# A change to a kernel

A Trainium2 kernel in raw Bass. Each change is traced through the code before it is run; then its result is given, and at the end why.

## The inputs

From the reference program:

~~~python
D_MODEL = 1024
BATCH = 1
SEQ = 256
DEPTH = 2
DEC_BATCH = 8
DEC_SEQ = 1
PAST_LEN = 2048
PAGE_SIZE = 128
N_LAYERS_A = (DEPTH + 1) // 2
N_LAYERS_B = DEPTH // 2
DN_HEADS = 8
DN_DK = 128
DN_DV = 128
DN_QK_W = DN_HEADS * DN_DK
DN_V_W = DN_HEADS * DN_DV
CONV_WIDTH = 4
CONV_CH = 2 * DN_QK_W + DN_V_W
CHUNK = 64
POOL_WINDOWS = (2, 4, 8, 16)
POOL_GROUPS = len(POOL_WINDOWS)
POOL_W = D_MODEL
POOL_GW = POOL_W // POOL_GROUPS
POOL_BUF = max(POOL_WINDOWS) - 1
N_MEM = 256
X_HEADS = 4
X_DH = 128
X_W = X_HEADS * X_DH
D_FF = 2816
N_EXPERTS = 8
TOP_K = 2
D_FF_EXPERT = 3584
A_IN_W = CONV_CH + DN_V_W + 2 * DN_HEADS + X_W
A_MIX_W = DN_V_W + X_W
B_IN_W = POOL_W + X_W
B_MIX_W = POOL_W + X_W
EPS = 1e-6
kernel_name = "hybrid_deltanet_pool_memxattn_decode_step"
_drawn_inputs = setup_inputs
def setup_inputs(seed: int = 0) -> dict:
    key = jax.random.key(seed)
    ks = iter(jax.random.split(key, 40))
    def nrm(shape, scale):
        return jax.random.normal(next(ks), shape, jnp.float32) * scale
    def gain(shape):
        return 1.0 + nrm(shape, 0.1)
    na, nb = N_LAYERS_A, N_LAYERS_B
    return {
        'x_prompt': nrm((BATCH, SEQ, D_MODEL), 1.0),
        'x_sample': nrm((DEC_BATCH, DEC_SEQ, D_MODEL), 1.0),
        'state_dn': nrm((na, DEC_BATCH, DN_HEADS, DN_DK, DN_DV), 0.1),
        'state_dn_conv': nrm((na, DEC_BATCH, CONV_WIDTH - 1, CONV_CH), 1.0),
        'state_pool': nrm((nb, DEC_BATCH, POOL_BUF, POOL_W), 1.0),
        'cache_mem_k': nrm((DEPTH, DEC_BATCH, N_MEM, X_HEADS, X_DH), 1.0),
        'cache_mem_v': nrm((DEPTH, DEC_BATCH, N_MEM, X_HEADS, X_DH), 1.0),
        'mem_prompt': nrm((BATCH, N_MEM, D_MODEL), 1.0),
        'a_norm1': gain((na, D_MODEL)),
        'a_w_in': nrm((na, D_MODEL, A_IN_W), D_MODEL ** -0.5),
        'a_conv_w': nrm((na, CONV_WIDTH, CONV_CH), CONV_WIDTH ** -0.5),
        'a_a_log': jnp.log(jax.random.uniform(next(ks), (na, DN_HEADS), jnp.float32, 1.0, 16.0)),
        'a_dt_bias': -4.0 + nrm((na, DN_HEADS), 0.5),
        'a_o_norm': gain((na, DN_DV)),
        'a_w_out': nrm((na, A_MIX_W, D_MODEL), A_MIX_W ** -0.5),
        'a_norm2': gain((na, D_MODEL)),
        'a_ffn_wi': nrm((na, D_MODEL, 2 * D_FF), D_MODEL ** -0.5),
        'a_ffn_wo': nrm((na, D_FF, D_MODEL), D_FF ** -0.5),
        'b_norm1': gain((nb, D_MODEL)),
        'b_w_in': nrm((nb, D_MODEL, B_IN_W), D_MODEL ** -0.5),
        'b_pool_w': nrm((nb, POOL_GROUPS, POOL_GW, POOL_GW), POOL_GW ** -0.5),
        'b_pool_scale': gain((nb, POOL_W)),
        'b_w_out': nrm((nb, B_MIX_W, D_MODEL), B_MIX_W ** -0.5),
        'b_norm2': gain((nb, D_MODEL)),
        'b_router': nrm((nb, D_MODEL, N_EXPERTS), D_MODEL ** -0.5),
        'b_moe_wi': nrm((nb, N_EXPERTS, D_MODEL, 2 * D_FF_EXPERT), D_MODEL ** -0.5),
        'b_moe_wo': nrm((nb, N_EXPERTS, D_FF_EXPERT, D_MODEL), D_FF_EXPERT ** -0.5),
        'm_norm': gain((DEPTH, D_MODEL)),
        'm_w_k': nrm((DEPTH, D_MODEL, X_W), D_MODEL ** -0.5),
        'm_w_v': nrm((DEPTH, D_MODEL, X_W), D_MODEL ** -0.5),
        'final_norm': gain((D_MODEL,)),
    }
def setup_inputs(seed=0):
    import zlib
    import numpy as np
    out = dict(_drawn_inputs(seed))
    spreads = {}
    factors = {}
    for name, (base, spread) in spreads.items():
        noise = np.random.default_rng([zlib.crc32(name.encode()), seed]).standard_normal(out[name].shape)
        drawn = base * np.exp(spread * noise) if base else spread * noise
        out[name] = __import__('jax').numpy.asarray(drawn.astype(out[name].dtype))
    for name, factor in factors.items():
        out[name] = (out[name] * factor).astype(out[name].dtype)
    return out
~~~

## The kernel

This version passes the check below. Parts that the changes do not touch are left out, as marked.

~~~python
from contextlib import ExitStack
import numpy as np
import concourse.bass as bass
from concourse import mybir
F32 = mybir.dt.float32
F32R = mybir.dt.float32r
I32 = mybir.dt.int32
ALU = mybir.AluOpType
ACT = mybir.ActivationFunctionType
AX = mybir.AxisListType.X
P = 128
D = 1024
KD = D // P
SEQ, NS = 256, 8
# ... lines 15 to 17 left out
CW = 4
CT = 24
PRE = CW - 1 + SEQ + CW * NS
ACTW = PRE - (CW - 1)
# ... lines 22 to 32 left out
SG, SL = 3, 32
C = SG * SL
ROUNDS = -(-T // C)
PW = 15
# ... lines 37 to 40 left out
DSET = 2
ARENA = DRAW * DCH + DSET * 2 * DCH
WREG = 28672
FQ = FE // 8
UCH = 4 * FQ
XCH = 2 * D
NUP, NDOWN = 4 * KD, KE // 2
PERX = NUP + NDOWN
RUP, RDOWN = WREG // UCH, WREG // XCH
RSTART = WREG // 2
assert RUP * UCH == WREG and RDOWN * XCH == WREG and NUP % RUP == 0 and NDOWN == RDOWN
# ... lines 52 to 57 stand in the diff
         ("a_out", 8, 12 * P, True), ("wi", 22, 2048, True),
         ("wo", 16, FT // 2 * P, True), ("b_in", 6, 2048, True), ("vc1", 1, 2048, False), ("b_out", 8, 12 * P, True)]
POOL_ORDER = [6, 7, 4, 5, 2, 3, 0, 1]
# ... lines 61 to 69 left out
DENSE = [(kind, i) for kind, n, _, _ in KINDS for i in range(n)]
ND = len(DENSE)
AT = {c: n for n, c in enumerate(DENSE)}
WIDTH = {kind: w for kind, _, w, _ in KINDS}
SPLIT = {kind: x for kind, _, _, x in KINDS}
HALVED = [n for n, (kind, _) in enumerate(DENSE) if SPLIT[kind]]
TURN = {n: q for q, n in enumerate(HALVED)}
# ... lines 77 to 89 left out
def build(nc, ins, outs):
    ctx = ExitStack()
    with ctx:
# ... lines 93 to 115 left out
        PP = [ctx.enter_context(nc.psum_tensor(f"PP{i}", [P, 1024], F32)) for i in range(4)]
        def bank(b):
            return PP[b // 2][:, (b % 2) * 512:(b % 2) * 512 + 512]
# ... lines 119 to 125 left out
        def cut(buf, at, n):
            return buf[:, at:at + n]
# ... lines 128 to 150 left out
        def gat_(name, off, n, dt=F32):
            return nc.alloc_sbuf_tensor_at(name, [P, n], dt, offset=gbase + 4 * off)
        gen = gat_("gen", 0, GEN)
# ... lines 154 to 196 left out
        DS = SC + 4096
        kq = cut(gen, DS, 128).rearrange("p (n c) -> p n c", c=2)
        v64 = cut(gen, DS + 128, 64)
        kqd = cut(gen, DS + 192, 64)
# ... lines 201 to 205 left out
        own16 = cut(gen, DS + 1728, 16)
# ... lines 207 to 216 left out
        pst = cut(ring, arena, 8 * 135)
        assert KD * PCOL == 3192 and 5240 + KD * NS * PW <= 6400 and 7552 + 2 * T <= SCN
        pfix = cut(small, 512, 128)
# ... lines 220 to 228 stand in the diff
        xrow = cut(gen, 13312, SG * 2 * P)
        hT = cut(gen, 3072, SG * KE * SL)
        home = [cut(hbuf, 0, D), cut(hbuf, D, D), cut(gen, 14400, D)]
        gfin = cut(gen, 15424, D)
        y1 = [cut(gen, D * t, D) for t in range(3)]
        y2 = [cut(gen, o, D) for o in (10240, 11264, 13312)]
        ysq = [cut(gen, o, D) for o in (4096, 5120, 7680)]
        yth, ytl = gat_("yth", 3072, D, F32R), gat_("ytl", 6656, D, F32R)
        esil = [cut(ubuf, FQ * i, FQ) for i in range(SG)]
        hslot = [cut(gen, 6656 + FQ * i, FQ) for i in range(SG)]
        spread = gat_("spread", 8704, 384, F32R)
        chosen = cut(gen, 9088, 3 * C)
# ... lines 241 to 274 left out
        chunk_loaded = [sem(f"chunk_loaded{i}") for i in range(RUP)]
        slot_loaded = [sem(f"slot_loaded{i}") for i in range(DRAW)]
        names = {}
        def s(name):
            if name not in names:
                names[name] = sem(name)
            return names[name]
# ... lines 282 to 293 left out
        def dense_high(a, n):
            x, q = arrived(a, n), TURN[n]
            if q >= DSET:
                name, count = read_by(HALVED[q - DSET])
                a.wait_ge(s(name), count)
            a.activation(halves(n)[0], x, ACT.Copy).then_inc(s("d_hi"), 1)
        def dense_low(v, n):
            v.wait_ge(s("d_hi"), TURN[n] + 1)
            high, low = halves(n)
            v.tensor_tensor(low, draw[n % DRAW][:, 0:WIDTH[DENSE[n][0]]], high.bitcast(F32), ALU.subtract)\
                .then_inc(s("d_lo"), 1)
        def up_of(c):
            return cut(ring, (RSTART + c % RUP * UCH) % WREG, UCH)
        def down_of(j):
# ... lines 308 to 319 stand in the diff
                for q in range(4):
                    n = 16 * r + 4 * q + g
                    sl = state[:, n * P:(n + 1) * P]
                    ins_ = v.scalar_tensor_tensor(out=sl, in0=sl, scalar=sgb[:, n:n + 1], in1=bank(4 + g)[:, q * P:(q + 1) * P],
                                                  op0=ALU.mult, op1=ALU.add)
                ins_.then_inc(s("state_new"), 1)
        @block.sync
        def _(sp):
            sp.dma_start(gains[:, :], ins["gains"]).then_inc(s("memory_loaded"), 16)
            for n, (kind, i) in enumerate(DENSE):
# ... lines 330 to 338 left out
                def cached(kind_, x, home_):
                    sp.dma_start(idle[home_], ins[kind_][x]).then_inc(chunk_loaded[4 + home_], 16)
# ... lines 341 to 369 left out
                if (kind, i) == ("b_in", 4):
                    sp.wait_ge(s("wo_mm"), 2 * KD)
                    for x in range(4):
                        sp.dma_start(cache_of(x), ins["kc1"][x]).then_inc(chunk_loaded[x], 16)
                if (kind, i) == ("b_out", 0):
                    for x in range(4):
                        sp.wait_ge(s("cache_mm"), 9 + x)
                        sp.dma_start(cache_of(x), ins["vc1"][x] if x else ins["pool"][0]).then_inc(chunk_loaded[x], 16)
                if n >= DRAW:
                    old = n - DRAW
                    name, count = ("d_lo", TURN[old] + 1) if SPLIT[DENSE[old][0]] else read_by(old)
                    sp.wait_ge(s(name), count)
                sp.dma_start(draw[n % DRAW][:, 0:WIDTH[kind]], ins[kind][i]).then_inc(slot_loaded[n % DRAW], 16)
            def load_up(e, c):
                sp.dma_start(up_of(c), ins["w_up"][bass.ds(e * NUP + c, 1)].rearrange("a p n -> p (a n)"))\
                    .then_inc(chunk_loaded[UP_SEM[c % RUP]], 16)
            def load_down(e, j):
                sp.dma_start(down_of(j), ins["w_down"][bass.ds(e * NDOWN + j, 1)].rearrange("a p n -> p (a n)"))\
                    .then_inc(chunk_loaded[j], 16)
# ... lines 389 to 411 left out
            sp.wait_ge(s("xt_tok"), 3)
# ... lines 413 to 437 left out
        def _(pool):
# ... lines 439 to 459 left out
            for i in range(NST + 1):
                pool.dma_start(step_rows[i].rearrange("p (j n) -> p j n", j=4), zrow[0:C].unsqueeze(1).to_broadcast([C, 4, 256]))\
# ... lines 462 to 469 left out
            pool.dma_start(poolbuf, ins["poolbuf"]).then_inc(s("poolbuf_loaded"), 16)
            pool.wait_ge(s("pool_state"), 2)
# ... lines 472 to 479 stand in the diff
            for t in range(3):
                n = P if t < 2 else NS
                for j in range(2):
                    pool.indirect_dma_start(rows, bass.IndirectOffsetOnAxis(place_i[0:n, 3 * j + t:3 * j + t + 1], 0),
                                            xtok[0:n, t, :], None).then_inc(s("rows_written"), 16)
            pool.wait_ge(s("y_out"), 1)
            pool.dma_start(step_rows[NST], yslot[0:C]).then_inc(s("y_stored"), 16)
# ... lines 487 to 489 left out
            with pool.Fori(0, last_step) as st:
                pool.wait_ge(s("xs_ready"), st + 1)
                following = step_rows[bass.ds(st + 1, 1)].rearrange("a (s p) n -> p (a s) n", s=SG)
                for q in range(4):
                    pool.dma_start(xrow[SL * q:SL * (q + 1)].rearrange("p (s c) -> p s c", s=SG), following[:, :, 2 * P * q:2 * P * (q + 1)])\
                        .then_inc(s("xrow_loaded"), 16)
                pool.wait_ge(s("y_out"), st + 2)
                pool.dma_start(step_rows[bass.ds(st, 1)].rearrange("a p n -> p (a n)"), yslot[0:C]).then_inc(s("y_stored"), 16)
# ... lines 498 to 506 left out
        def _(a):
            own = [0]
            def link(ins_):
                own[0] += 1
                ins_.then_inc(s("act_own"), 1)
# ... lines 512 to 514 left out
            def high(dst, src, n, tiles, ready):
                for k in tiles:
                    ready(k)
                    a.activation(dst[:, k * n:(k + 1) * n], src[:, k, :], ACT.Copy).then_inc(s("m_hi"), 1)
# ... lines 519 to 524 left out
            def memory_high(l):
                for k in range(KD):
                    g = (GM0, GM1)[l] + k
                    a.activation(memh[l][:, k * NM:(k + 1) * NM], memT[:, k, :], ACT.Copy, scale=gains[:, g:g + 1]).then_inc(s("m_hi"), 1)
            x = arrived(a, 0)
            a.activation(halves(0)[0][:, 0:DCH // 2], x[:, 0:DCH // 2], ACT.Copy).then_inc(s("m_hi"), 1)
            a.activation(halves(0)[0][:, DCH // 2:DCH], x[:, DCH // 2:DCH], ACT.Copy).then_inc(s("d_hi"), 1)
# ... lines 532 to 558 left out
            a.activation(gba[:, 0:2, :], bank(1)[:, 0:32].rearrange("p (t c) -> p t c", t=2), ACT.Copy).then_inc(s("gba_out"), 1)
            a.activation(gba[0:NS, 2, :], bank(1)[0:NS, 32:48], ACT.Copy).then_inc(s("gba_out"), 1)
# ... lines 561 to 568 left out
            def history(m0, m1):
                cb = convio[:, 0:576].rearrange("p (m b j) -> p m b j", m=CT, b=NS)
                for b in range(NS):
                    a.activation(smp[:, m0:m1, b, 0:CW - 1], cb[:, m0:m1, b, :], ACT.Copy).then_inc(s("conv_rows"), 1)
# ... lines 573 to 585 left out
            def prompt_turned(l, t, src):
                a.wait_ge(s("att_tr"), 3 * l + t + 1)
                a.activation(PrT[l].rearrange("p (n t c) -> p n t c", t=2, c=P)[:, :, t, :],
                             src[:, :].rearrange("p (n c) -> p n c", c=P), ACT.Copy).then_inc(s("att_pt"), 1)
# ... lines 590 to 593 left out
            def sample_weights(l, src):
                a.wait_ge(s("att_tr"), 3 * l + 3)
                a.activation(p_diag[l].rearrange("p (m f) -> p m f", m=MT * XH)[:, :, 0:NS * NS:NS + 1],
                             src[:, 0:MT * P].rearrange("p (m r) -> p m r", r=32)[:, :, 0:NS], ACT.Copy).then_inc(s("sat_in"), 1)
# ... lines 598 to 673 left out
            for lv in range(1, NLVL):
                for st in range(4):
                    a.wait_ge(s("dl_tt"), 4 * (lv - 1) + st + 1)
                    a.activation(half(Tb[st // 2], st % 2), bank(st), ACT.Copy).then_inc(s("dl_t"), 1)
                for st in range(4):
                    a.wait_ge(s("dl_xx"), 4 * (lv - 1) + st + 1)
                    a.activation(half(Xb[st // 2], st % 2), bank(st), ACT.Copy).then_inc(s("dl_x"), 1)
                if lv == 1:
                    a.wait_ge(s("sd_rows"), 2)
                    a.activation(urow, bank(6)[:, 0:P], ACT.Copy).then_inc(s("sd_row"), 1)
            def inverted(c):
                for g in range(2):
                    a.wait_ge(s("dl_uu"), 2 * c + g + 1)
                    a.activation(half(Tb[c], g), bank(2 * c + g), ACT.Copy).then_inc(s("dl_u"), 1)
# ... lines 688 to 699 left out
            a.activation(cat_h[:, H:H + XH, :], cat[:, H:H + XH, :], ACT.Copy).then_inc(s("m_hi"), 1)
            a.wait_ge(s("dl_o"), 1)
            a.activation(cat[:, 0:H, parts[0]], PP[3][:, :].rearrange("p (m c) -> p m c", m=H), ACT.Copy).then_inc(s("dl_cat"), 1)
# ... lines 703 to 707 left out
            a.activation(cat_h[:, 0:H, parts[0]], cat[:, 0:H, parts[0]], ACT.Copy).then_inc(s("m_hi"), 1)
# ... lines 709 to 711 left out
            a.activation(cat[:, 0:H, SEQ - P:SEQ], PP[2][:, :].rearrange("p (m c) -> p m c", m=H), ACT.Copy).then_inc(s("dl_cat"), 1)
# ... lines 713 to 716 left out
            for i in range(2):
                a.wait_ge(s("on_done"), 2 + i)
                a.activation(cat_h[:, 4 * i:4 * i + 4, parts[1]], cat[:, 4 * i:4 * i + 4, parts[1]], ACT.Copy).then_inc(s("m_hi"), 1)
            a.wait_ge(s("state_stored1"), 32)
            dense_high(a, AT["a_out", 1])
            def residual_norm(i, last, b):
                for t in range(KD):
# ... lines 724 to 726 left out
                    a.wait_ge(s("h_new"), (i - 2) * KD + t + 1)
# ... lines 728 to 735 left out
            for f in range(FT):
# ... lines 737 to 742 left out
                a.activation(hidh[:, f * T:(f + 1) * T], hidf[f % 2], ACT.Copy).then_inc(s("hid_hi"), 1)
# ... lines 744 to 764 left out
            a.activation(cat_hb[:, H:H + XH, 0:SEQ], PP[0][:, :].rearrange("p (m c) -> p m c", m=XH), ACT.Copy).then_inc(s("m_hi"), 1)
# ... lines 766 to 780 left out
            for t in range(KD - DSET):
                next_high(AT["b_out", t])
                if t == 4:
# ... lines 784 to 786 left out
                    a.activation(home[2][0:NS, 0:512], bank(5)[0:NS, :], ACT.Copy).then_inc(s("xt_out"), 1)
# ... lines 788 to 791 left out
            for t in range(2):
                token_square(t, 1, slice(512, D))
            token_square(2, 1, slice(0, 512)).then_inc(s("norm_sq"), 1)
# ... lines 795 to 809 stand in the diff
            last_step = a.value_load(nsteps_i[0:1, 1:2], min_val=E - 1, max_val=NST - 1)
            def expert(st, last):
                for b in range(2):
                    if b:
                        a.wait_ge(s("up_h"), st * (2 * SG) + SG)
                    a.wait_ge(s("w_used"), st * PERX + (16 * b + KD))
                    for g in range(SG):
                        a.activation(esil[g], bank(g)[:, 0:FQ], ACT.Silu).then_inc(s("up_sil"), 1)
                if last:
                    a.wait_ge(s("pos_mm"), 2)
                    a.activation(spread[0:C, :], bank(0)[0:C, 0:384], ACT.Copy).then_inc(s("xt_hi"), 1)
                    a.activation(yroot[:, 0:1], epsc[:, 0:1], ACT.Sqrt)
                    for g in range(2):
                        a.wait_ge(s("y_part"), st * 2 + (g + 3))
                        a.activation(yth[0:C, g * 512:(g + 1) * 512], yslot[0:C, g * 512:(g + 1) * 512], ACT.Copy)\
                            .then_inc(s("xt_hi"), 1)
            with a.Fori(0, last_step) as st:
                expert(st, False)
            expert(last_step, True)
            for t in range(3):
                n = P if t < 2 else NS
                a.wait_ge(s("y_sum"), 7 + t)
                link(a.activation(ysq[t][0:n, :], y1[t][0:n, :], ACT.Square, accum_out=ysum[0:n, t:t + 1]))
                a.activation(yroot[0:n, t:t + 1], ysum[0:n, t:t + 1], ACT.Sqrt, bias=epsc[0:n, 0:1], scale=1.0 / D)\
                    .then_inc(s("norm_rt"), 1)
        @block.vector
        def _(v):
            own = [0]
            def link(ins_):
                own[0] += 1
                ins_.then_inc(s("dve_own"), 1)
# ... lines 841 to 851 left out
            def add_squares(buf, i, n):
                for k in range(KD):
                    v.wait_ge(s("norm_sq"), i * KD + k + 1)
                    if k:
                        ins_ = v.tensor_tensor(buf[:, k * n:(k + 1) * n], buf[:, k * n:(k + 1) * n], buf[:, (k - 1) * n:k * n], ALU.add)
                        if k < KD - 1:
                            link(ins_)
                        else:
                            ins_.then_inc(s("norm_u"), 1)
# ... lines 861 to 887 left out
            v.tensor_tensor(halves(0)[1][:, DCH // 2:DCH], draw[0][:, DCH // 2:DCH], halves(0)[0][:, DCH // 2:DCH].bitcast(F32),
                            ALU.subtract).then_inc(s("d_lo"), 1)
# ... lines 890 to 974 left out
            def convolved(g):
# ... lines 976 to 980 left out
                for j in range(CW):
                    for m in range(2 * g, 2 * g + 2):
# ... lines 983 to 985 left out
                        ins_ = v.tensor_scalar(act[:, m, :], pre[:, m, 0:ACTW], tap, None, ALU.mult) if j == 0 else \
                            v.scalar_tensor_tensor(out=act[:, m, :], in0=pre[:, m, j:j + ACTW], scalar=tap,
                                                   in1=act[:, m, :], op0=ALU.mult, op1=ALU.add)
                        ins_.then_inc(s("conv_tap") if j < CW - 1 else s("conv_done"), 1)
# ... lines 990 to 1028 left out
            for b in range(NS):
                ins_ = v.tensor_copy(cio[:, :, 3 + 3 * b:6 + 3 * b], smp[:, :, b, 1:CW])
            ins_.then_inc(s("conv_state"), 1)
# ... lines 1032 to 1043 left out
            def sample_columns():
# ... lines 1045 to 1047 left out
                v.tensor_copy(kq[:, :, 0].rearrange("p (b x) -> p b x", x=H), cols64(8))
                v.tensor_copy(kq[:, :, 1].rearrange("p (b x) -> p b x", x=H), cols64(0))
                v.memset(kpad, 0.0)
                v.memset(upad, 0.0)
                v.reduce_sum(own16, ident.rearrange("p (g c) -> p c g", g=4)[:, 0:16, :], AX)
                link(v.tensor_copy(as_bx(v64), cols64(16)))
                v.wait_ge(s("diag_zero"), 3)
                for c in range(2):
# ... lines 1056 to 1062 stand in the diff
                if lv >= 2:
                    v.wait_ge(s("dl_xx"), 4 * (lv - 2) + 2 * c + 2)
                mask = consts[:, CLVL + lv * P:CLVL + (lv + 1) * P].unsqueeze(1).to_broadcast([P, H, P])
                v.tensor_tensor(heads(MLb[c]), heads(MTb[c]), mask, ALU.mult).then_inc(s("dl_ml"), 1)
            def first_level(c):
                level_mask(0, c)
                v.wait_ge(s("dl_ml"), c + 1)
                for g in range(2):
                    v.tensor_tensor(heads(Ub[c])[:, 4 * g:4 * g + 4, :], ident.unsqueeze(1).to_broadcast([P, 4, P]),
                                    heads(MLb[c])[:, 4 * g:4 * g + 4, :], ALU.subtract).then_inc(s("dl_um"), 1)
            def decay_mask(c):
                v.wait_ge(s("dl_grow"), c + 1)
                v.tensor_tensor(heads((MLb[0], Ub[1])[c]), heads(PP[2 * c][:, :]), neg.unsqueeze(1).to_broadcast([P, H, P]), ALU.add)\
# ... lines 1076 to 1118 left out
            def sample_rows():
# ... lines 1120 to 1124 left out
                link(v.tensor_tensor(u64, v64, t64, ALU.subtract))
# ... lines 1126 to 1130 left out
                v.tensor_tensor(cat[:, 0:H, SEQ:T].rearrange("p x b -> p b x"), as_bx(t64), as_bx(qku), ALU.add)\
                    .then_inc(s("sd_cat"), 1)
            def block(r):
                if r == 0:
                    v.wait_ge(s("sd_row"), 3)
# ... lines 1136 to 1142 stand in the diff
                if lv == 2:
                    block(0)
                if 2 <= lv < 5:
# ... lines 1146 to 1150 left out
                for st in range(4):
                    v.wait_ge(s("dl_du"), 4 * (lv - 1) + st + 1)
                    u_half = Ub[st // 2][:, st % 2 * 512:(st % 2 + 1) * 512]
                    v.tensor_tensor(u_half, u_half, bank(st), ALU.subtract).then_inc(s("dl_um"), 1)
# ... lines 1155 to 1175 left out
            v.tensor_tensor(Xb[1], vtok[1], Xb[1], ALU.subtract).then_inc(s("dl_r"), 1)
# ... lines 1177 to 1186 left out
            for i in range(2):
                ev = cat[:, 0:H, parts[1]].rearrange("p (r j) t -> p j r t", j=4)[:, 2 * i:2 * i + 2]
                rows_ = PP[2 + i][:, :].rearrange("p (j f) -> p j f", j=2)[:, :, 0:2 * tail_].rearrange("p j (r t) -> p j r t", r=2)
                ins_ = v.tensor_tensor(ev, ev, rows_, ALU.mult)
            ins_.then_inc(s("on_done"), 2)
# ... lines 1192 to 1196 left out
            v.tensor_tensor(Sb, Sb, PP[0][:, :], ALU.add).then_inc(s("S_done"), 1)
            dense_low(v, AT["a_out", 1])
            v.wait_ge(s("kv_S_stored"), 80)
            def residual(name, chunks, banks, i, g):
                for t in range(KD):
# ... lines 1202 to 1204 left out
                    v.tensor_tensor(h[:, t, :], h[:, t, :], bank(banks[t])[:, 0:T], ALU.add).then_inc(s("h_new"), 1)
# ... lines 1206 to 1209 left out
            def scaled(i, t, g):
# ... lines 1211 to 1216 left out
                if t:
                    ins_ = v.tensor_tensor(sq[:, t * T:(t + 1) * T], sq[:, t * T:(t + 1) * T], sq[:, (t - 1) * T:t * T], ALU.add)
                    if t < KD - 1:
                        link(ins_)
                    else:
                        ins_.then_inc(s("norm_u"), 1)
            residual("aout", 1, [2, 3, 4, 5, 6, 7, 0, 1], 2, GA2)
            inverse_root(2, rs, T)
            def hidden_low(f):
                v.wait_ge(s("hid_hi"), f + 1)
                sl = slice(f * T, (f + 1) * T)
                v.tensor_tensor(hidl[:, sl], hidf[f % 2], hidh[:, sl].bitcast(F32), ALU.subtract).then_inc(s("hid_lo"), 1)
# ... lines 1229 to 1261 left out
            for b in range(NS):
                ins_ = v.tensor_copy(psv[:, :, b, 0:PW], pbv[:, :, b, :])
# ... lines 1264 to 1276 left out
            def pool_less(n, m0, w, own_, frm):
# ... lines 1278 to 1288 left out
                v.tensor_tensor(out[:, :, 0:16], fx, own_[:, :, PW:PW + 16], ALU.subtract).then_inc(s("pool_d"), 1)
# ... lines 1290 to 1296 left out
            def pool_low(n):
                for q in range(2 * n, 2 * n + 2):
# ... lines 1299 to 1301 left out
                    v.scalar_tensor_tensor(out=cat_lb[:, m, :], in0=bank(POOL_BANK[q])[:, 0:T], scalar=gains[:, GPS + m:GPS + m + 1],
                                           in1=cat_hb[:, m, :].bitcast(F32), op0=ALU.mult, op1=ALU.subtract).then_inc(s("m_lo"), 1)
# ... lines 1304 to 1339 left out
            for b in range(NS):
                ins_ = v.tensor_copy(pstv[:, :, PW + PW * b:PW + PW * (b + 1)], psv[:, :, b, 1:PW + 1])
            ins_.then_inc(s("pool_state"), 1)
            v.memset(picked, 0.0)
            v.memset(tsum, 1.0).then_inc(s("zeroed"), 1)
            for t in range(KD):
                v.wait_ge(s("bout_mm"), t + 1)
                v.tensor_tensor(h[:, t, :], h[:, t, :], bank(OUT_BANK[t])[:, 0:T], ALU.add).then_inc(s("h_new"), 1)
# ... lines 1348 to 1365 left out
            v.tensor_tensor(tsum[:, 0:3], tsum[:, 0:3], tsum[:, 3:6], ALU.add).then_inc(s("norm_ss"), 1)
            v.wait_ge(s("norm_rt"), 5)
            link(v.reciprocal(tinv, troot))
            def token_rows(t):
                n = P if t < 2 else NS
                v.scalar_tensor_tensor(out=xtok[0:n, t, :], in0=PP[t][:, :] if t < 2 else home[2][0:n, :],
                                       scalar=tinv[0:n, t:t + 1], in1=grow2[0:n, :], op0=ALU.mult, op1=ALU.mult)\
                    .then_inc(s("xt_tok"), 1)
# ... lines 1374 to 1378 left out
            link(v.tensor_scalar(rr[6], sel, 1e4, -1e4, ALU.mult, ALU.add))
            link(v.tensor_tensor(posx, pos.rearrange("p (t e) -> p t e", t=3)[:, :, 0],
                                 rr[6].rearrange("p (t e) -> p t e", t=3)[:, :, 0], ALU.add))
            for t in range(3):
# ... lines 1383 to 1394 stand in the diff
            for r in range(1, ROUNDS):
                link(v.scalar_tensor_tensor(out=cnt8[:, 9:10], in0=cnt8[:, 8:9], scalar=float(r * C), in1=cnt8[:, 9:10],
# ... lines 1397 to 1406 stand in the diff
            v.tensor_tensor(rr[1].rearrange("p (t e) -> p t e", t=3), rr[1].rearrange("p (t e) -> p t e", t=3),
                            tinv.unsqueeze(2).to_broadcast([P, 3, E]), ALU.mult).then_inc(s("rt_sub"), 1)
# ... lines 1409 to 1411 left out
            link(v.tensor_tensor(by_token(far), by_token(pos), iota[:, 0:E].unsqueeze(1).to_broadcast([P, 3, E]), ALU.add))
            v.tensor_scalar(rr[6], pos, C - 0.5, float((E - 1) * C), ALU.is_gt, ALU.mult)
            v.tensor_scalar(rr[7], pos, 2 * C - 0.5, float((E - 1) * C), ALU.is_gt, ALU.mult)
            link(v.scalar_tensor_tensor(out=by_token(far), in0=iota[:, 0:E].unsqueeze(1).to_broadcast([P, 3, E]),
                                        scalar=float(C - 1), in1=by_token(far), op0=ALU.mult, op1=ALU.add))
            link(v.tensor_tensor(far, far, rr[6], ALU.add))
            link(v.tensor_tensor(far, far, rr[7], ALU.add))
# ... lines 1419 to 1437 left out
            def last_rows():
# ... lines 1439 to 1445 left out
                for t in range(3):
                    v.tensor_scalar(chosen[:, t * C:(t + 1) * C], iota[:, 0:C], row_late[:, t:t + 1], None, ALU.is_equal)\
                        .then_inc(s("disp"), 1)
            def collect(t, j):
# ... lines 1450 to 1455 left out
                v.scalar_tensor_tensor(out=y1[t][0:n, :], in0=(y1, y2)[j][t][0:n, :], scalar=share[0:n, 3 * j + t:3 * j + t + 1],
                                       in1=(home, y1)[j][t][0:n, :], op0=ALU.mult, op1=ALU.add).then_inc(s("y_sum"), 1)
            def rows_out(st, last):
                z1, z2 = bank(6), bank(7)
                for h in range(2):
                    v.tensor_copy(yslot[2 * SL:C, 512 * h:512 * (h + 1)], z2[64 * h:64 * h + SL, :]).then_inc(s("y_part"), 1)
                for h in range(2):
# ... lines 1463 to 1465 left out
                    ins_ = v.tensor_tensor(half, half, z2[64 * h + SL:64 * (h + 1), :], ALU.add)
                    if last:
                        ins_.then_inc(s("y_part"), 1)
                    elif h:
                        ins_.then_inc(s("y_out"), 1)
            def expert(st, last):
                for b in range(2):
# ... lines 1473 to 1476 left out
                    for g in range(SG):
                        v.wait_ge(s("up_sil"), st * (2 * SG) + (n0 + g + 1))
                        v.tensor_tensor(hslot[g], esil[g], bank(SG + g)[:, 0:FQ], ALU.mult).then_inc(s("up_h"), 1)
                    for g in range(SG):
                        v.wait_ge(s("up_h"), st * (2 * SG) + (n0 + g + 1))
                        at_ = g * KE * SL + b * FQ
                        ins_ = v.transpose(hT[:, at_:at_ + FQ], hslot[g])
                    ins_.then_inc(s("h_turned"), 1)
# ... lines 1485 to 1490 left out
                else:
                    v.wait_ge(s("xrow_loaded"), st * 64 + 64)
                    for g in range(SG):
                        ins_ = v.transpose(xs[:, g * 2 * P:(g + 1) * 2 * P], xrow[:, g * 2 * P:(g + 1) * 2 * P])
                    ins_.then_inc(s("xs_ready"), 1)
                v.wait_ge(s("w_used"), st * PERX + PERX)
                v.wait_ge(s("y_stored"), st * 16 + 16)
# ... lines 1498 to 1504 stand in the diff
            v.wait_ge(s("consts_loaded"), 80)
            with v.Fori(0, last_step) as st:
                expert(st, False)
            expert(last_step, True)
            def last_part(t, n):
                v.wait_ge(s("pos_mm"), t + 3)
                v.wait_ge(s("y_sum"), 4 + t)
                v.scalar_tensor_tensor(out=y1[t][0:n, :], in0=PP[t][0:n, :], scalar=share_last[0:n, t:t + 1],
                                       in1=y1[t][0:n, :], op0=ALU.mult, op1=ALU.add).then_inc(s("y_sum"), 1)
# ... lines 1514 to 1525 left out
        def _(t_):
# ... lines 1527 to 1758 left out
            brow(1, PP[2])
            pe.wait_ge(s("dl_pt"), 2)
            tokens(1, 16, PP[3])
# ... lines 1762 to 1768 stand in the diff
                mm = pe.matmul(bank(4)[32 * g:32 * g + 32, 0:P], kq_diag[:, 32 * n:32 * (n + 1)], state[:, n * P:(n + 1) * P],
                               start=(n < 4), stop=(n >= DBH - 4))
            mm.then_inc(s("sd_mm"), 1)
            pe.matmul(bank(5)[:, 0:64], ones[:, :], kqd, start=True, stop=True)
# ... lines 1773 to 1779 stand in the diff
                    if r:
                        pe.wait_ge(s("state_new"), 4 * (r - 1) + g + 1)
                    pe.matmul(bank(4 + g), krow[32 * g:32 * g + 32, :], ublk[r % 2][32 * g:32 * g + 32, :], start=True, stop=True)\
# ... lines 1783 to 1890 left out
            for f in range(FT):
# ... lines 1892 to 1896 left out
                for g in range(2):
                    if f == 0:
                        pe.wait_ge(s("h_new"), KD - 1 + g)
# ... lines 1900 to 1917 left out
            def b_tile(t):
# ... lines 1919 to 1921 left out
                elif t:
                    pe.wait_ge(s("h_new"), KD + t + 1)
                tile(bank(B_BANK[t])[:, 0:T], w, (t % 2) * P, (uh[2], ul[2]), T, square,
                     ready=(lambda i: base_b + i + 1) if t == 0 else None).then_inc(s("bin_mm"), 1)
            def in_ring(x, count):
                pe.wait_ge(chunk_loaded[x], 16 * count)
# ... lines 1928 to 1938 left out
            def routed(k):
                pe.wait_ge(s("h_new"), 2 * KD + max(k + 1, 2))
                if k == 4:
                    pe.wait_ge(s("xt_out"), 1)
# ... lines 1943 to 1948 left out
                if k == KD - 1:
                    pe.matmul(bank(4)[:, 0:3 * E], ones[:, :], pick[:, 0:1].to_broadcast([P, 3 * E]), start=False, stop=True)                        .then_inc(s("logits_mm"), 1)
# ... lines 1951 to 1990 left out
            for t in range(KD):
                w = weights(AT["b_out", t], 12)
                if t >= 4:
                    pe.wait_ge(s("h_new"), 2 * KD + t - 1)
# ... lines 1995 to 1999 left out
                    routed(t - 1)
            routed(KD - 1)
# ... lines 2002 to 2007 stand in the diff
                pe.matmul(pos[:, (j + 1) * E:4 * E].rearrange("p (n e) -> p n e", n=n), ones[:, :],
# ... lines 2009 to 2029 stand in the diff
                pe.wait_ge(chunk_loaded[i], st * (16 * LOADS[i]) + 16 * (EARLIER[i] + lap + 1))
            def expert(st, last):
                def up(c):
                    b, k = c // 16, c % KD
                    landed(st, UP_SEM[c % RUP], c // RUP)
                    w = up_of(c)
                    for g in range(SG):
                        for q in range(4):
                            at_ = (g * KD + k) * SL
                            mm = pe.matmul(bank((c // KD % 2) * SG + g)[SL * q:SL * (q + 1), 0:FQ], xs[:, at_:at_ + SL],
# ... lines 2040 to 2058 left out
                pe.wait_ge(s("xs_ready"), st + 1)
                for c in range(NUP):
                    if c == 16:
                        pe.wait_ge(s("up_sil"), st * (2 * SG) + SG)
                    if c == 24:
                        pe.wait_ge(s("up_h"), st * (2 * SG) + SG)
                    up(c)
                if last:
                    pe.wait_ge(s("disp"), 6)
                    pe.wait_ge(s("up_sil"), st * (2 * SG) + (SG + 1))
                    for t in range(3):
                        mm = pe.transpose(bank(0)[0:C, t * P:(t + 1) * P], chosen[:, t * C:(t + 1) * C], ident)
# ... lines 2071 to 2073 left out
                    if j in (0, NDOWN // 2):
                        pe.wait_ge(s("h_turned"), st * 2 + (1 if j == 0 else 2))
                    down(j)
# ... lines 2077 to 2087 stand in the diff
                                       start=(done == "xt_hi"), stop=(done == "xt_lo"))
                mm.then_inc(s("pos_mm"), 1)
def kernel(**inputs):
    import concourse.bacc as bacc
    from concourse.bass_utils import run_bass_kernel_spmd
    f = {k: np.asarray(v) for k, v in inputs.items()}
    def fm(x):
# ... lines 2095 to 2112 left out
    J, I = i[:, None], i[None, :]
# ... lines 2114 to 2164 left out
    S = o["S"].reshape(P, H, P).transpose(1, 0, 2)[None, None]
# ... lines 2166 to 2173 left out
~~~

## The check

Each version is built for the chip and then run in the instruction-level simulator with its race detector on. The run must end, and the outputs must be finite and agree with the reference within bounds. A version can fail by a data race, a semaphore race, a deadlock, NaN or inf, wrong values, a read of memory that it has not written, or a refusal by the build. The simulator fills memory that was never written with NaN and refuses most reads of bytes that still belong to an earlier tile.

## Change 1, to the kernel above

~~~diff
--- before.py
+++ after.py
@@ -52,6 +52,7 @@
 assert RSTART % UCH == 0 and RSTART % XCH == 0
 UP_SEM = [0, 1, 2, 3, 4, 5, 6, 14, 7, 8, 9, 10, 11, 12, 13, 15]
 LOADS = [3] * RDOWN + [2] * (RUP - RDOWN)
+GATHER_BANK = [4, 6, 7]
 EARLIER = [2, 2, 2, 2, 3, 3, 2] + [0] * 9
 NLVL = 7
 KINDS = [("mkv", 8, 2048, True), ("a_in", 18, 2048, True),
@@ -220,9 +221,7 @@
         xtok = cut(gen, 0, 3 * D).rearrange("p (t c) -> p t c", t=3)
         xs = cut(gen, 10240, SG * KD * SL)
         yslot = cut(gen, 12288, D)
-        disp = gat_("disp", 13312, 3 * C, F32R)
-        xth = gat_("xth", 3072, 3 * D, F32R)
-        xtl = gat_("xtl", 6656, 3 * D, F32R)
+        disp = cut(gen, 13312, 3 * C)
         grow2 = cut(gen, 15424, D)
         sqx = [[cut(ubuf, 0, 512), cut(ubuf, 512, 512)], [cut(ubuf, D, 512), cut(ubuf, D + 512, 512)],
                [cut(gen, 9728, 512), cut(gen, 16448, 512)]]
@@ -308,12 +307,6 @@
             return cut(ring, (RSTART + j * XCH) % WREG, XCH)
         def cache_of(x):
             return cut(ring, ARENA + x * 2048, 2048)
-        def by_quarters(t, n):
-            return xtok[0:n, t, :].rearrange("p (q k i) -> p k q i", q=4, k=KD)
-        def turned_view(x, t, n):
-            return x[0:n, t * D:(t + 1) * D].rearrange("p (k q i) -> p k q i", q=4, k=KD)
-        def gathered(out):
-            return out[:, :].rearrange("p (k n) -> p k n", n=P)[:, :, 0:C].rearrange("p k (s c) -> p s k c", s=SG)
         def new_state(v, r):
             for g in range(4):
                 v.wait_ge(s("sd_outer"), 4 * r + g + 1)
@@ -472,8 +465,7 @@
             store(outs["pool"], pst)
             pool.wait_ge(s("pm_mm"), KD)
             pool.wait_ge(s("bin_mm"), 12)
-            for x in (xth, xtl):
-                pool.memset(x[:, 2 * D:3 * D].bitcast(F32), 0.0).then_inc(s("rest_zero"), 1)
+            pool.memset(xtok[:, 2, :], 0.0).then_inc(s("rest_zero"), 1)
             pool.wait_ge(s("rows_zeroed"), 16 * (NST + 1))
             pool.wait_ge(s("xt_tok"), 3)
             pool.wait_ge(s("places"), 1)
@@ -795,15 +787,9 @@
             a.activation(home[2][0:NS, 512:D], bank(5)[0:NS, :], ACT.Copy).then_inc(s("xt_out"), 1)
             a.wait_ge(s("norm_ss"), 5)
             a.activation(troot, tsum[:, 0:3], ACT.Sqrt, bias=epsc[:, 0:1], scale=1.0 / D).then_inc(s("norm_rt"), 1)
-            a.wait_ge(s("rest_zero"), 2)
-            for t in range(3):
-                n = P if t < 2 else NS
+            for t in range(2):
                 a.wait_ge(s("xt_tok"), t + 1)
-                a.activation(turned_view(xth, t, n), by_quarters(t, n), ACT.Copy).then_inc(s("xt_hi"), 1)
-            for t in range(2):
                 a.activation(home[t], PP[t][:, :], ACT.Copy).then_inc(s("xt_out"), 1)
-            a.wait_ge(s("gat_mm"), 1)
-            a.activation(xs.rearrange("p (s k c) -> p s k c", s=SG, k=KD), gathered(PP[3]), ACT.Copy).then_inc(s("xt_out"), 1)
             a.wait_ge(s("rt_sub"), 2)
             a.activation(rr[1], rr[1], ACT.Exp).then_inc(s("gate_exp"), 1)
             a.wait_ge(s("steps_known"), 1)
@@ -1056,7 +1042,7 @@
                     for g in range(4):
                         v.tensor_copy(kq_diag[:, 32 * g + c:32 * g + c + 130 * 15 + 1:130], kq[:, g:DBH:4, c])
                 v.tensor_copy(padded(kpad), by_group(kq[:, :, 0]))
-                v.tensor_tensor(kqd, kq[:, :, 0], kq[:, :, 1], ALU.mult).then_inc(s("sd_cols"), 1)
+                v.tensor_tensor(kqd, kq[:, :, 0], kq[:, :, 1], ALU.mult).then_inc(s("sd_in"), 1)
             def level_mask(lv, c):
                 if lv == 1:
                     v.wait_ge(s("dl_um"), 2 * c + 2)
@@ -1136,7 +1122,7 @@
                 if r >= 2:
                     v.wait_ge(s("sd_outer"), 4 * (r - 1))
                 v.tensor_tensor(ublk[r % 2].rearrange("p (n c) -> p n c", c=P), urow.unsqueeze(1).to_broadcast([P, 4, P]),
-                                own16[:, 4 * r:4 * r + 4].unsqueeze(2).to_broadcast([P, 4, P]), ALU.mult).then_inc(s("sd_blk"), 1)
+                                own16[:, 4 * r:4 * r + 4].unsqueeze(2).to_broadcast([P, 4, P]), ALU.mult).then_inc(s("sd_in"), 1)
             for lv in range(1, NLVL):
                 if lv == 1:
                     sample_rows()
@@ -1383,12 +1369,8 @@
                 v.tensor_scalar(disp[:, t * C:(t + 1) * C], iota[:, 0:C], posx[:, t:t + 1], None, ALU.is_equal).then_inc(s("disp"), 1)
             token_rows(1)
             v.wait_ge(s("xt_out"), 2)
+            v.wait_ge(s("rest_zero"), 1)
             token_rows(2)
-            v.wait_ge(s("rest_zero"), 2)
-            for t in range(3):
-                n = P if t < 2 else NS
-                v.wait_ge(s("xt_hi"), t + 1)
-                v.tensor_tensor(turned_view(xtl, t, n), by_quarters(t, n), turned_view(xth, t, n).bitcast(F32), ALU.subtract).then_inc(s("xt_lo"), 1)
             v.tensor_copy(cnt8[:, 0:8], posb[:, 3 * E:4 * E])
             link(v.memset(cnt8[:, 9:10], 1.0))
             link(v.reduce_max(cnt8[:, 8:9], cnt8[:, 0:8], AX))
@@ -1397,10 +1379,10 @@
                                             op0=ALU.is_gt, op1=ALU.add))
             v.tensor_copy(nsteps_i[:, 0:1], cnt8[:, 9:10])
             v.tensor_scalar(nsteps_i[:, 1:2], cnt8[:, 9:10], float(E), -1.0, ALU.mult, ALU.add).then_inc(s("steps_known"), 1)
-            v.wait_ge(s("gat_mm"), 2)
-            v.wait_ge(s("xt_out"), 5)
-            xs4 = xs.rearrange("p (s k c) -> p s k c", s=SG, k=KD)
-            v.tensor_tensor(xs4, xs4, gathered(PP[2]), ALU.add).then_inc(s("xs_ready"), 1)
+            v.wait_ge(s("gat_mm"), 1)
+            for g in range(SG):
+                ins_ = v.transpose(xs[:, g * 2 * P:(g + 1) * 2 * P], bank(GATHER_BANK[g])[:, 0:2 * P])
+            ins_.then_inc(s("xs_ready"), 1)
             link(v.reduce_max(mx[:, 0:3], lg, AX))
             link(v.tensor_tensor(rr[1].rearrange("p (t e) -> p t e", t=3), lg, mx[:, 0:3].unsqueeze(2).to_broadcast([P, 3, E]),
                                  ALU.subtract))
@@ -1498,7 +1480,7 @@
                 rows_out(st, last)
                 if last:
                     for g in range(2):
-                        v.wait_ge(s("xt_hi"), g + 5)
+                        v.wait_ge(s("xt_hi"), g + 2)
                         v.tensor_tensor(ytl[0:C, g * 512:(g + 1) * 512], yslot[0:C, g * 512:(g + 1) * 512],
                                         yth[0:C, g * 512:(g + 1) * 512].bitcast(F32), ALU.subtract).then_inc(s("xt_lo"), 1)
             v.wait_ge(s("xt_out"), 4)
@@ -1762,7 +1744,7 @@
             pe.wait_ge(s("dl_kt"), 1)
             tokens(1, 8, PP[0])
             pe.wait_ge(s("dl_mt"), 4)
-            pe.wait_ge(s("sd_cols"), 1)
+            pe.wait_ge(s("sd_in"), 1)
             pe.wait_ge(s("state_loaded"), 64)
             for n in range(DBH):
                 g = n % 4
@@ -1773,7 +1755,7 @@
             pe.wait_ge(s("dl_vt"), 2)
             pe.transpose(bank(6)[:, 0:P], kpad, ident).then_inc(s("sd_rows"), 1)
             def outer(r):
-                pe.wait_ge(s("sd_blk"), r + 1)
+                pe.wait_ge(s("sd_in"), r + 2)
                 if r == 0:
                     pe.wait_ge(s("sd_cat"), 1)
                 for g in range(4):
@@ -2002,6 +1984,11 @@
             pos = bank(6)[:, 0:4 * E]
             pe.wait_ge(s("h_new"), 3 * KD)
             pe.matmul(pos, ones[:, :], pick[:, 0:1].to_broadcast([P, 4 * E]), start=True, stop=False)
+            pe.wait_ge(chunk_loaded[0], 16 * EARLIER[0] + 16)
+            def unread(count):
+                for _ in range(count):
+                    pe.matmul(bank(7), up_of(0)[:, 0:P], up_of(0)[:, 0:512], start=True, stop=True)
+            unread(2)
             pe.wait_ge(s("rt_sub"), 1)
             for j in range(2):
                 n = 3 - j
@@ -2009,21 +1996,17 @@
                           picked[:, j * E:(j + 1) * E].unsqueeze(1).to_broadcast([P, n, E]), start=False, stop=False)
             pe.matmul(pos[:, 3 * E:4 * E], ones[0:NS, :], picked[0:NS, 2 * E:3 * E], start=False, stop=False)
             pe.matmul(pos, stri, picked, start=False, stop=True).then_inc(s("pos_mm"), 1)
-            pe.wait_ge(s("h_new"), 3 * KD)
-            pe.wait_ge(s("xt_out"), 2)
-            pe.wait_ge(chunk_loaded[0], 16 * EARLIER[0] + 16)
-            for _ in range(4):
-                pe.matmul(bank(5), up_of(0)[:, 0:P], up_of(0)[:, 0:512], start=True, stop=True)
-            pe.wait_ge(s("disp"), 3)
-            pe.wait_ge(s("rest_zero"), 2)
-            for x, done, out in ((xth, "xt_hi", PP[3]), (xtl, "xt_lo", PP[2])):
-                pe.wait_ge(s(done), 3)
-                for k in range(KD):
-                    for t in range(3):
-                        mm = pe.matmul(out[:, k * P:k * P + C], x[:, t * D + k * P:t * D + (k + 1) * P], disp[:, t * C:(t + 1) * C], start=(t == 0), stop=(t == 2))
-                mm.then_inc(s("gat_mm"), 1)
+            unread(2)
+            pe.wait_ge(s("rest_zero"), 1)
+            for t in range(3):
+                pe.wait_ge(s("disp"), t + 1)
+                pe.wait_ge(s("xt_tok"), t + 1)
+                for g in range(SG):
+                    for q in range(4):
+                        mm = pe.matmul(bank(GATHER_BANK[g])[SL * q:SL * (q + 1), 0:2 * P], disp[:, t * C + g * SL:t * C + (g + 1) * SL],
+                                       xtok[:, t, 2 * P * q:2 * P * (q + 1)], start=(t == 0), stop=(t == 2))
+            mm.then_inc(s("gat_mm"), 1)
             pe.wait_ge(s("xt_out"), 4)
-            pe.wait_ge(s("xt_tok"), 2)
             pe.wait_ge(s("steps_known"), 1)
             last_step = pe.value_load(nsteps_i[0:1, 1:2], min_val=E - 1, max_val=NST - 1)
             def landed(st, i, lap):
@@ -2077,11 +2060,11 @@
             with pe.Fori(0, last_step) as st:
                 expert(st, False)
             expert(last_step, True)
-            pe.wait_ge(s("xt_hi"), 4)
+            pe.wait_ge(s("xt_hi"), 1)
             for t in range(3):
                 n = P if t < 2 else NS
                 for g in range(2):
-                    for x, done, had in ((yth, "xt_hi", 5), (ytl, "xt_lo", 4)):
+                    for x, done, had in ((yth, "xt_hi", 2), (ytl, "xt_lo", 1)):
                         if t == 0:
                             pe.wait_ge(s(done), g + had)
                         mm = pe.matmul(PP[t][0:n, g * 512:(g + 1) * 512], spread[0:C, t * P:t * P + n], x[0:C, g * 512:(g + 1) * 512],
~~~

### Trace

1. Hunks in order.
 - `GATHER_BANK = [4, 6, 7]` is added.
 - `disp` becomes F32 at gen 13312. `xth` and `xtl` go.
 - The three view helpers go.
 - Pool zeroes `xtok[:, 2, :]`, and `rest_zero` counts to 1 instead of 2.
 - ACT drops three `xt_hi` copies and one `xs` copy (the fifth `xt_out`).
 - `sd_cols` and `sd_blk` become `sd_in` on DVE and PE.
 - DVE waits for `rest_zero` before `token_rows(2)` and drops three `xt_lo` subtractions. It fills `xs` by three transposes from PSUM.
 - The tail counts of `xt_hi` and `xt_lo` shift.
 - PE moves its `unread` matmuls to bank 7 and earlier. The gather becomes 36 fp32 matmuls into banks 4, 6 and 7.

2. `sd_in`. DVE adds 1 at `kqd`, then 1 per `block(r)`, in program order. PE waits for 1, then for `r + 2`: 2 for r=0, 3 for r=1. Both increments come from one in-order engine, so value 1 can only be `kqd`. The two printed waits agree.

3. `xt_hi`. Increments now: `spread` 1, `yth` halves 2 and 3. DVE waits `g + 2` = 2, 3. PE waits 1, then `g + 2`. `xt_lo`: `ytl` gives 1 and 2, and PE waits `g + 1`. The pairs match. `xt_out`: two from `home[2]`, two from `home[t]`, total 4; PE and DVE wait for 4.

4. Gather shapes. `disp[:, t*96 + g*32 : +32]` gives K=128, M=32. `xtok[:, t, 256q:256q+256]` gives N=256, both F32. The output is partitions 32q..32q+31, columns 0..255 of one bank. That is 1 KiB per partition, inside a bank, and its start is a legal column tile.

5. Does one group's `start` clear another's bits? For fixed g the four q use four quadrants of one bank, and each g has its own bank. The Trainium skill's PSUM page puts the zero region at bank × written quadrants. At t=0 each of 12 regions is started once; t=1 and t=2 add. Groups stay open side by side in different regions, so nothing is lost.

6. Layout. The bank holds row 32q+c, column 32k+i = token in slot 32g+c, feature 256q+32k+i. A 32×32 block transpose gives `xs[32q+i, g*256+32k+c]`. `up` reads `(g*KD+k)*SL`, the same column, with partition 32q+i. The old `(q k i) -> k q i` view gave partition 32q+i of chunk k the feature 256q+32k+i. Equal. The in-loop path fills `xrow` with the same arrangement and transposes it the same way.

7. Is the transpose source legal? VectorE may read PSUM, one tensor input, fp32 aligned; the output is in SBUF. The PSUM page allows that, and the vector page's 32×32 rule gives 128×256 as whole blocks.

8. Rows of the third tile. DVE writes `xtok[0:8, 2, :]`; PE contracts over 128 partitions. Pool's memset covers rows 8..127. DVE waits `rest_zero` 1 before `token_rows(2)`, so the memset cannot erase rows 0..7. PE waits `rest_zero` 1 and `xt_tok` 3 at t=2. Every contracted byte is written and ordered.

9. Does the memset hit bytes still in use? It used to cover gen 5120..6143 and 8704..9727; it now covers 2048..3071, behind the unchanged waits `pool_state` 2, `pm_mm` 8 and `bin_mm` 12. Pool inputs and b_in operands are finished by then. b_out may still be running, and the placement of `cat_hb`, `cat_lb` and other gen tenants is left out. No printed line shows a live tenant there; this stays an open risk.

10. Bank 6 also holds `pos`. PE writes it at g=1 once `disp` 1 and `xt_tok` 1 are met, while DVE later executes `v.tensor_copy(cnt8[:, 0:8], posb[:, 3 * E:4 * E])`. Is `posb` that bank? In the passing version PE wrote `PP[3]`, whose first half is bank 6, after only `xt_hi` 3, `disp` 3 and `rest_zero` 2. DVE's `posb` read followed with no order against it, at columns 24..31 that the k=0 matmul overwrites. The detector would have reported it, so `posb` is not in bank 6. `pos` in `far` is not in bank 6 either: it was read even later, after the old gather. The build of `posx` comes before `disp` 1 on DVE.

11. Bank 4 holds logits. `lg` is read after the gather both before and after the change. The old gather overwrote bank 4 (`PP[2]`) and DVE waited `gat_mm` 2 first, so `lg` is a copy elsewhere. ACT's earlier PSUM reads precede `norm_rt` 5, which precedes `tinv` and `xt_tok` 1. ACT is strict FIFO, so those reads precede the gather.

12. Bank 7 is written by `unread(2)` after `h_new` 24. That count covers three residual passes of 8, so the last DVE residual reads are finished. ACT at that stage reads `PP[0]`, `PP[1]` and bank 5 in printed lines. Bank 5 is no longer written here, so dropping the `xt_out` 2 wait costs nothing. The gather's start at t=0 then overwrites the `unread` results in the columns it uses, on the same engine.

13. PE now waits `chunk_loaded[0]` 48 before `pos_mm`. Does that load depend on `pos_mm`? SP's load order near `sp.wait_ge(s("xt_tok"), 3)` is left out. That wait fits the `gfin` load, which reuses `grow2` at 15424 and must follow `token_rows(2)`. If the first expert load stood after it, `disp` would need `pos_mm` and PE would need the load: a cycle. No printed line places it there, so it remains a risk.

14. After the gather. `xs_ready` 1 follows the last transpose, and PE waits for it before `up` reuses bank 4; down's reuse of 6 and 7 is later. Banks 0..3 are freed by `xt_tok` 3 and `xt_out` 4. `xrow` overlays `disp`, but Pool loads it only after `xs_ready`, hence after `gat_mm`.

15. ACT writes `home[0]` over `hbuf` after `xt_tok` 1, without the intervening old copies. That token row needs `norm_rt` 5, hence squares over all tiles and their PE transposes. The logits matmuls feed `picked`; its exact place before `token_rows(0)` is left out, but the first printed wait for `home[0]`, `xt_tok` 1, is the one the old code also passed first.
 Correction: the old code reached `home[0]` only after `xt_tok` 3, which implied `pos_mm`. Whether every read of the old `hbuf` contents is over by `xt_tok` 1, the unseen lines decide.

16. Weighing. Counts, layout, accumulation regions and reuse of banks close on printed lines. The riskiest new access is the early memset of `xtok[:, 2, :]`. Its order against `token_rows(2)` closes at `v.wait_ge(s("rest_zero"), 1)`, while its order against older tenants rests on `bin_mm` 12 and `pm_mm` 8. The next risks are the earlier chunk wait and the earlier `home[0]` write. No fault is shown; the forecast is a pass, with a data race as the likeliest alternative.

Verdict before the run: it passes the check (chance of passing: 71 in 100).

### Result

The version passed the check. It also gave the right result on a Trainium2 chip.

## Why change 1 passed

A near version failed with a data race:

~~~text
PsumBankConflict: PSUM bank conflict (core 0): DVE READ(PP0) and the earlier Activation READ(PP0) both use PSUM bank 0, partitions 0-31, and nothing orders them: the earlier instruction is Activation instruction #470 and engine DVE is only synchronized with Activation instructions through #469.
Prior Instruction I-2636 : ACT Activation out=[dt.float32@hbuf_set:[[2112, 128], [1, 1024]]] in=[dt.float32@PP0_set:[[1024, 128], [1, 1024]], 0, 1, 0] func=ActivationFunctionType.Copy  update:S[xt_out]++1
[cut]
~~~

From that version to this one (the hunks that bear on the fault; 7 others are left out):

~~~diff
--- before.py
+++ after.py
@@ -789,4 +789,5 @@
             a.activation(troot, tsum[:, 0:3], ACT.Sqrt, bias=epsc[:, 0:1], scale=1.0 / D).then_inc(s("norm_rt"), 1)
             for t in range(2):
+                a.wait_ge(s("xt_tok"), t + 1)
                 a.activation(home[t], PP[t][:, :], ACT.Copy).then_inc(s("xt_out"), 1)
             a.wait_ge(s("rt_sub"), 2)
~~~

The easiest place to break is bank sharing between two readers. DVE's `token_rows(t)` takes `in0=PP[t][:, :]` for t < 2, and ACT copies the same `PP[t][:, :]` into `home[t]`. The change removes the ACT copies into `xth`. It keeps `a.wait_ge(s("xt_tok"), t + 1)` and puts it in front of each `home[t]` copy. `token_rows(t)` increments `xt_tok`, so DVE's read of `PP[t]` ends before ACT's read starts.

The near version has no such wait. Its message names the ACT copy out of PP0 with `update:S[xt_out]++1`, instruction #470, against a DVE read of PP0, bank 0, partitions 0-31. DVE was synchronized through #469, likely the Sqrt just before the loop, which increments `norm_rt` that DVE awaits. The DVE instruction is cut off; it is likely `token_rows(0)`. The other seven differing hunks are not printed.

The deciding rule is in the message and in the Trainium skill's PSUM page: two engines on one bank and quadrant at once collide, reads against reads included. Before the change, ACT passed `xt_tok` 3 in its `xth` loop before either `home` copy. The gather also holds: 12 bank-quadrant regions, each started once at t=0.

The trace in hindsight. The forecast was right. Steps 5, 6 and 8 carry the gather; step 15 reaches the deciding wait, but treats it as protection of `home[0]`'s old contents and never sets ACT's read of `PP[t]` against DVE's. Step 14 only counts `xt_tok` 3 and `xt_out` 4 for PE.
Step 8, "Pool's memset covers rows 8..127": `xtok[:, 2, :]` is all 128 rows; the DVE wait lets rows 0..7 be rewritten afterwards.
Step 10, "after only `xt_hi` 3, `disp` 3 and `rest_zero` 2": `h_new` 24, `xt_out` 2 and `chunk_loaded[0]` 48 also preceded; none orders the `posb` copy.
Steps 9, 10, 11, 13 and 15 rested on left-out lines. The pass settles for the simulator the doubts about old tenants, the load cycle and `home[0]`.

To carry over. When removed copies carried an engine's wait, check that what remains still orders its PSUM reads against another engine's reads of the same bank and quadrant, since two reads also collide.
